# A change to a kernel

A Trainium2 kernel in Tile for eight cores. Each change is traced through the code before it is run; then its result is given, and at the end why.

## The inputs

From the reference program:

~~~python
D_MODEL = 1024
BATCH = 1
SEQ = 1024
DEPTH = 2
GRID_W = 64
CTX_LEN = 256
N_MIXERS = 4
ATT_HEADS = 8
ATT_DK = 64
ATT_DV = 2 * ATT_DK
ATT_QK_WIDTH = ATT_HEADS * 2 * ATT_DK
ATT_WIDTH = ATT_HEADS * ATT_DV
Q_BLOCK = 128
ROPE_BASE = 10000.0
CONF_WIDTH = D_MODEL
CONF_KW = 31
SC_WIDTH = D_MODEL
SC_KW = 3
POOL_WIDTH = D_MODEL
POOL_WINDOWS = (2, 4, 8, 16)
POOL_GROUP = POOL_WIDTH // len(POOL_WINDOWS)
DEEPNORM_ALPHA = (2 * DEPTH) ** 0.25
DEEPNORM_BETA = (8 * DEPTH) ** -0.25
LN_EPS = 1e-5
kernel_name = "hybrid_interleaved_diffusion_block"
_drawn_inputs = setup_float32
def setup_float32(seed: int = 0) -> dict:
    key = jax.random.key(0)
    ks = iter(jax.random.split(key, 64))
    nrm = lambda shape, s: jax.random.normal(next(ks), shape, jnp.float32) * s
    nA, nB, nC, nD = (_layers_of_kind(k) for k in range(N_MIXERS))
    D = D_MODEL
    return {
        "x": nrm((BATCH, SEQ, D), 1.0),
        "c": nrm((BATCH, D), 1.0),
        "ctx": nrm((BATCH, CTX_LEN, D), 1.0),
        "c_ctx": nrm((D,), 1.0),
        "mod_w": nrm((DEPTH, D, 3 * D), D ** -0.5),
        "mod_b": nrm((DEPTH, 3 * D), 0.02),
        "ln_g": 1.0 + nrm((DEPTH, D), 0.05),
        "ln_b": nrm((DEPTH, D), 0.02),
        "attn_w_in": nrm((nA, D, 2 * ATT_QK_WIDTH + 2 * ATT_WIDTH), D ** -0.5),
        "attn_w_out": nrm((nA, ATT_WIDTH, D), ATT_WIDTH ** -0.5 * DEEPNORM_BETA),
        "attn_lambda_q1": nrm((nA, ATT_DK), 0.1),
        "attn_lambda_k1": nrm((nA, ATT_DK), 0.1),
        "attn_lambda_q2": nrm((nA, ATT_DK), 0.1),
        "attn_lambda_k2": nrm((nA, ATT_DK), 0.1),
        "attn_subln_g": 1.0 + nrm((nA, ATT_DV), 0.05),
        "conf_w_in": nrm((nB, D, 3 * CONF_WIDTH), D ** -0.5),
        "conf_dw_w": nrm((nB, CONF_KW, CONF_WIDTH), CONF_KW ** -0.5),
        "conf_dw_b": nrm((nB, CONF_WIDTH), 0.02),
        "conf_ln_g": 1.0 + nrm((nB, CONF_WIDTH), 0.05),
        "conf_ln_b": nrm((nB, CONF_WIDTH), 0.02),
        "conf_w_out": nrm((nB, CONF_WIDTH, D), CONF_WIDTH ** -0.5 * DEEPNORM_BETA),
        "sc_w_in": nrm((nC, D, 4 * SC_WIDTH), D ** -0.5),
        "sc_conv_w": nrm((nC, SC_KW, SC_WIDTH), SC_KW ** -0.5),
        "sc_w_out": nrm((nC, SC_WIDTH, D), SC_WIDTH ** -0.5 * DEEPNORM_BETA),
        "pool_w_in": nrm((nD, D, 2 * POOL_WIDTH), D ** -0.5),
        "pool_w_group": nrm((nD, len(POOL_WINDOWS), POOL_GROUP, POOL_GROUP), POOL_GROUP ** -0.5),
        "pool_scale": 1.0 + nrm((nD, POOL_WIDTH), 0.1),
        "pool_w_out": nrm((nD, POOL_WIDTH, D), POOL_WIDTH ** -0.5 * DEEPNORM_BETA),
    }
def setup_float32(seed=0):
    import zlib
    import numpy as np
    out = dict(_drawn_inputs(seed))
    spreads = {}
    factors = {'mod_b': 5.643,
     'attn_lambda_q1': 200.0,
     'attn_lambda_q2': 45.952,
     'attn_lambda_k2': 23.464,
     'attn_subln_g': 8.0,
     'conf_dw_b': 8.0,
     'conf_ln_g': 8.0,
     'conf_ln_b': 29.984}
    for name, (base, spread) in spreads.items():
        noise = np.random.default_rng([zlib.crc32(name.encode()), seed]).standard_normal(out[name].shape)
        drawn = base * np.exp(spread * noise) if base else spread * noise
        out[name] = __import__('jax').numpy.asarray(drawn.astype(out[name].dtype))
    for name, factor in factors.items():
        out[name] = (out[name] * factor).astype(out[name].dtype)
    return out
def setup_inputs():
    return {k: jnp.asarray(v).astype(jnp.bfloat16) for k, v in setup_float32(0).items()}
~~~

## The kernel

This version passes the check below. Parts that the changes do not touch are left out, as marked.

~~~python
import math
import numpy as np
import ml_dtypes
import concourse.bass as bass
from concourse import mybir
from concourse.libnrt import logical_to_physical_core_id, get_dma_mask_from_physical
BF = mybir.dt.bfloat16
F32 = mybir.dt.float32
AF = mybir.ActivationFunctionType
OP = mybir.AluOpType
AX = mybir.AxisListType
G = [list(range(8))]
W8 = ("core_a", "core_b", "hbm")
ALPHA = math.sqrt(2.0)
EPS = 1e-5
# ... lines 16 to 26 left out
def _consts():
    bf = ml_dtypes.bfloat16
    t = np.arange(1024)
    inv = 1.0 / (10000.0 ** (np.arange(0, 32, 2, dtype=np.float32) / 32))
# ... lines 31 to 51 left out
def kernel(tc, ins, outs):
# ... lines 53 to 60 left out
    with tc.sbuf_pool(name="sb", bufs=1) as sb, tc.sbuf_pool(name="wk", bufs=2) as wk, \
            tc.psum_pool(name="ps", bufs=1) as pp, \
            tc.manual_schedule(engines={mybir.EngineType.PE, mybir.EngineType.DVE, mybir.EngineType.Activation}):
        def S(shape, dt, name, tag=None):
            return sb.tile(shape, dt, name=name, tag=tag or name)
        def big():
            return pp.tile([128, 1024], F32, name="big", tag="big", bufs=2)
        def av(name):
            return pp.tile([128, 512], F32, name=name, tag="av", bufs=3)
        pre = [True]
        def misc(shape, dt):
            if pre[0]:
                return pp.tile(shape, dt, name="avm", tag="av", bufs=3)
            return pp.tile(shape, dt, name="misc", tag="misc", bufs=1)
        ld = nc.sync.dma_start
        xo = S([128, 1024], BF, "xo")
# ... lines 77 to 80 left out
        warm = S([128, 512], BF, "warm")
        nc.vector.memset(warm[:], 0.0)
        mw0 = S([128, 8, 384], BF, "mw0", "mw")
        mb = S([1, 2, 384], BF, "mb")
        nc.scalar.dma_start(out=crow[0:8, :], in_=ins["c"].rearrange("o (k p) -> (o k) p", p=128))
        nc.scalar.dma_start(out=crow[8:16, :], in_=ins["c_ctx"].rearrange("(k p) -> k p", p=128))
        ld(out=xo[:], in_=ins["x"][0])
        ld(out=cb[:], in_=d_cb[:])
        ld(out=co[:], in_=ins["ctx"][0])
        ld(out=mw0[:], in_=ins["mod_w"][0].rearrange("(k p) n -> p k n", p=128))
        ld(out=mb[:], in_=ins["mod_b"].rearrange("(o l) n -> o l n", o=1))
        wact = S([1, 1], F32, "wact")
        nc.scalar.activation(wact[:], warm[0:1, 0:1], AF.Tanh)
        def fill(n):
            fp_ = pp.tile([128, 512], F32, name="fill", tag="misc", bufs=1)
# ... lines 96 to 101 stand in the diff
        ld(out=wa[0][:], in_=wi[:, :, bass.ds(pid * 128, 128)])
        ident = cb[:, 0:128]
        rm = cb[:, 128:256]
        e4 = cb[:, 256:288]
        msk = cb[0:32, 288:292]
        sel = cb[0:32, 292:300]
        onesb = cb[:, 300:428]
        identf = cf[:, 0:128]
        onesf = cf[:, 128:256]
# ... lines 111 to 116 stand in the diff
        def xtr(j):
            tps = pp.tile([128, 2, 160], BF, name="tps", tag="av", bufs=3)
            for i in range(2):
                k = 2 * j + i
                tr(tps[:, i, 0:128], xo[:, 128 * k:128 * k + 128], ident)
# ... lines 122 to 125 left out
        nc.scalar.activation(cth[:], crow[:], AF.Tanh, scale=0.5)
        csl = S([16, 128], BF, "csl")
        nc.vector.scalar_tensor_tensor(csl[:], cth[:], 1.0, crow[:], op0=OP.add, op1=OP.mult)
        ctp = misc([128, 16], BF)
# ... lines 130 to 134 left out
        colev = []
        def modcol(l, mw):
            mps = misc([128, 3, 2], F32)
            for i in range(3):
                cs = slice(128 * i, 128 * i + 128)
                for k in range(8):
                    mm(mps[:, i, :], lhsT=mw[:, k, cs], rhs=cT[:, :, k], start=(i == 0 and k == 0), stop=False, skip_group_check=True)
# ... lines 142 to 148 stand in the diff
        col0 = modcol(0, mw0)
        fill(4)
        mcr = [S([128, 24, 2], F32, f"modc{l}") for l in range(2)]
        with tc.collective(replica_groups=G, shared_outs=[xal[:], mcr[0][:]], sems=5) as cc:
            def agx(j):
                return cc.remote_dma_broadcast_einops(xall[j], xT[:, 2 * j:2 * j + 2, :], remote_sem=cc.sems[j],
                                                      repeat="R p k f -> S p R k f")
            n0 = agx(0)
            nr = cc.remote_dma_broadcast_einops(mcr[0][:].rearrange("p (r i) w -> p r (i w)", i=3), col0[:], remote_sem=cc.sems[4], repeat="R p f -> S p R f")
            cc.wait_inc(cc.sems[4], nr, acquire=[mcr[0][:]], block_collective=True)
            n1, n2, n3 = agx(1), agx(2), agx(3)
            fence0 = cc.wait_inc(cc.sems[0], n0, acquire=[xall[0]])
            cc.wait_inc(cc.sems[1], n1, acquire=[xall[1]])
            cc.wait_inc(cc.sems[2], n2, acquire=[xall[2]])
            fence1 = cc.wait_inc(cc.sems[3], n3, acquire=[xall[3]])
        def after(inst, fence):
            tc.add_manual_dep(inst.ins, fence.ins.name, mybir.DependencyInfo(mybir.DependencyClass.Sync, mybir.DependencyReason.DATA))
        def ldl(fence, **kw):
            after(nc.sync.dma_start(**kw), fence)
        ldl(colev[0], out=wa[1][:], in_=wi[:, :, bass.ds(pid * 128 + 1024, 128)])
        cos = S([128, 1024], BF, "cos")
        sin = S([128, 1024], BF, "sin")
        ldl(fence0, out=cos[:], in_=d_cos[:])
        ldl(fence0, out=sin[:], in_=d_sin[:])
        for j in (2, 3):
            ldl(fence0, out=wvz[:, :, 128 * (j - 2):128 * (j - 2) + 128], in_=wi[:, :, bass.ds(pid * 128 + j * 1024, 128)])
        mw1 = S([128, 8, 384], BF, "mw1", "mw")
        ldl(fence0, out=cf[:], in_=d_cf[:])
        ldl(fence0, out=mw1[:], in_=ins["mod_w"][1].rearrange("(k p) n -> p k n", p=128))
        wo = S([128, 8, 1024], BF, "wo")
# ... lines 179 to 186 stand in the diff
        ldl(fence0, out=vrow[8:16, :], in_=ins["conf_ln_b"].rearrange("o (k p) -> (o k) p", p=128))
        ldl(fence0, out=vrow[16:24, :], in_=ins["ln_g"][0:1].rearrange("o (k p) -> (o k) p", p=128))
        ldl(fence0, out=vrow[24:32, :], in_=ins["ln_b"][0:1].rearrange("o (k p) -> (o k) p", p=128))
        ldl(fence0, out=vrow[32:33, :], in_=ins["conf_dw_b"][:])
        wcr = S([32, 128], BF, "wcr")
        nc.vector.memset(wcr[:], 0.0)
        ldl(fence0, out=wcr[0:31, :], in_=ins["conf_dw_w"][0])
        W = {}
        wc = []
        rowb = []
        def modcols(l):
            sc = mcr[l]
            nc.vector.tensor_scalar_add(sc[:, 8:16, :], sc[:, 8:16, :], 1.0)
            return sc
        def misc1(shape, dt):
            return pp.tile(shape, dt, name="misc", tag="misc", bufs=1)
        def gate_diag(l, mc):
            gc = S([128, 8], F32, f"gatec{l}")
            nc.vector.tensor_scalar_mul(gc[:], mc[:, 16:24, 0], 1.0 / ALPHA)
            gd = S([128, 8, 128], BF, f"gated{l}", "gated")
            for k in range(8):
                nc.vector.tensor_scalar_mul(gd[:, k, :], ident, gc[:, k:k + 1])
            W["gd", l] = gd
            W["gr", l] = S([128, 1024], BF, f"gater{l}", "gater")
        def gate_mm(l, h):
            ps = misc1([128, 512], F32)
            mm(ps[:], lhsT=onesb, rhs=W["gd", l][:, 4 * h:4 * h + 4, :].rearrange("p a b -> p (a b)"), start=True, stop=True)
            W["gps", l, h] = ps
        def gate_ev(l, h):
            nc.vector.tensor_copy(W["gr", l][:, 512 * h:512 * h + 512], W["gps", l, h][:])
        mc0 = modcols(0)
        hx = [S([128, 1024], BF, f"hx{k}") for k in range(8)]
# ... lines 219 to 223 left out
        def mod_x(k):
# ... lines 225 to 227 left out
            nc.scalar.activation(hc[k][:].rearrange("p (r f) -> p r f", r=8), xa[:, :, k % 2, 128:160], AF.Identity,
                                 scale=mc0[:, 8 + k, 1:2], bias=mc0[:, k, 1:2])
# ... lines 230 to 233 left out
        def evac(which, h):
            t = wk.tile([128, 512], BF, name="qb", bufs=4)
            src = (qk0, qk1)[h][which]
# ... lines 237 to 243 left out
        def rope_sin(which, h):
            _, t1, ps, t2 = qb[which, h]
            nc.vector.tensor_mul(t2[:], ps, sin[:, 512 * h:512 * h + 512])
        def rope_add(which, h):
            _, t1, ps, t2 = qb[which, h]
            nc.vector.tensor_add((qT, kT)[which][:, 512 * h:512 * h + 512], t1[:], t2[:])
        for j in range(4):
            kk = (2 * j, 2 * j + 1)
# ... lines 252 to 262 left out
            if j == 0:
                gate_diag(0, mc0)
                gate_mm(0, 0)
            elif j == 1:
                gate_ev(0, 0)
                gate_mm(0, 1)
            elif j == 2:
                gate_ev(0, 1)
# ... lines 271 to 273 left out
        rope_sin(0, 0)
        rope_sin(1, 0)
        rope_add(0, 0)
        rope_add(1, 0)
        vts = [S([128, 129], BF, f"vt{t}") for t in range(10)]
# ... lines 279 to 298 stand in the diff
                for k in range(8):
                    mm(ps[:, 128 * i:128 * i + 128], lhsT=hc[k][:, 128 * i:128 * i + 128], rhs=wvz[:, k, 0:128],
                       start=(k == 0), stop=(k == 7))
            for i in range(2):
                nc.vector.tensor_copy(vts[8 + i][:, 0:128], ps[:, 128 * i:128 * i + 128])
        def rsqrt_(dst, var, eps):
            n = dst.shape[1]
# ... lines 306 to 326 stand in the diff
            nc.vector.tensor_mul(lpf[:, 1:2], lq[:, 2:3], lq[:, 3:4])
            lps = misc1([128, 2], F32)
            mm(lps[:], lhsT=onesf[0:64, :], rhs=lpf[:], start=True, stop=True)
            le = S([128, 2], F32, "le")
            nc.scalar.activation(le[:], lps[:], AF.Exp)
            nlam = S([128, 1], F32, "nlam")
# ... lines 333 to 349 stand in the diff
                                    in1=msk.unsqueeze(1).unsqueeze(3).to_broadcast([32, 4, 4, 32]), op=OP.mult)
            W["wrep"] = wrep
        def prep_conv2():
            wrep = W["wrep"]
            wps = misc1([128, 32], F32)
            for g in range(4):
                mm(wps[:, 8 * g:8 * g + 8], lhsT=wrep[:, g].rearrange("p s c -> p (s c)"), rhs=sel, start=True, stop=True)
            wcol = S([128, 32], BF, "wcol")
            nc.vector.tensor_copy(wcol[:], wps[:])
# ... lines 359 to 368 stand in the diff
                for k in ks:
                    nc.vector.tensor_mul(w[:, k, :], w[:, k, :], W["gr", l][:])
            return f
        kcps = misc1([128, 256], F32)
        for k in range(8):
            mm(kcps[:], lhsT=wa[1][:, k, :], rhs=hc[k][:], start=(k == 0), stop=(k == 7))
# ... lines 375 to 381 stand in the diff
        pre[0] = False
        yT = S([128, 8, 128], BF, "yT")
        lrs = S([128, 16], F32, "lrs")
        og = S([128, 8, 128], BF, "og")
        rs = S([128, 8], F32, "rs")
        pts = {}
        accs = {}
        def score(s):
            qh, kt = s // 10, s % 10
            sp = big()
            ks = slice(128 * kt, 128 * kt + 128)
            for m in range(2):
                hp = slice(64 * m, 64 * m + 64)
                mm(sp[:, 512 * m:512 * m + 512], lhsT=kT[hp, ks], rhs=qT[hp, 512 * qh:512 * qh + 512], start=True, stop=True)
            p = wk.tile([128, 1024], BF, name="pexp", bufs=4)
            nc.scalar.activation(p[:], sp[:], AF.Exp, scale=0.125)
            pts[s] = p
# ... lines 399 to 402 left out
        def attend(s):
            qh, kt = s // 10, s % 10
# ... lines 405 to 407 left out
            for i in range(8):
                c0 = 512 * (i % 2) + 128 * (i // 2)
                mm(slot(accs[qh], i), lhsT=p[:, c0:c0 + 128], rhs=vts[kt][:], start=(kt == 0 and i in (0, 1, 6)),
                   stop=(kt == 9), skip_group_check=True)
# ... lines 412 to 415 left out
        def rows(qh):
            lr = lrs[:, 8 * qh:8 * qh + 8]
            lr2 = lr.rearrange("p (m q) -> p m q", m=2)
            for b, dst in enumerate((lr[:, 0:3], lr[:, 4:7], lr2[:, :, 3])):
                nc.vector.reciprocal(dst, view(accs[qh], b)[:, :, 128])
            lm = S([128, 4], F32, f"lm{qh}")
            nc.vector.tensor_scalar_mul(lm[:], lr[:, 4:8], W["nlam"][:])
            return lr, lm
# ... lines 424 to 430 stand in the diff
                copies[j](yT[:, 4 * qh + 2 * j:4 * qh + 2 * j + 2, :].rearrange("p a b -> p (a b)"), ptiles[j])
# ... lines 432 to 463 stand in the diff
        def post0c():
            pt = misc1([128, 512], F32)
            diag_t(0, (pt[:, 0:256], pt[:, 256:512]), (nc.vector.tensor_copy, nc.vector.tensor_copy))
        def safe_attention():
            qz = S([128, 2, 128], BF, "qz", "jk0")
            nc.vector.memset(qz[:], 0.0)
            with tc.For_i(0, 8) as qt:
                for m in range(2):
                    hp = slice(64 * m, 64 * m + 64)
                    nc.vector.tensor_copy(qz[hp, m, :], qT[hp, bass.ds(qt * 128, 128)])
                ls = wk.tile([128, 4], F32, name="ls")
                mx = wk.tile([128, 4], F32, name="mxs")
                acc = av("sacc")
                for m in range(2):
                    sa, sc = big(), big()
# ... lines 479 to 490 left out
                    for k2 in range(5):
# ... lines 492 to 497 left out
                        for i in range(2):
                            mm(acc[:, 256 * m:256 * m + 129], lhsT=pT[:, i, :], rhs=vts[2 * k2 + i][:],
                               start=(k2 == 0 and i == 0), stop=(k2 == 4 and i == 1))
                    nc.vector.reciprocal(ls[:, m:m + 1], acc[:, 256 * m + 128:256 * m + 129])
                nc.vector.tensor_mul(ls[:, 2:3], ls[:, 1:2], W["nlam"][:])
                t0 = wk.tile([128, 128], F32, name="st0", tag="t0", bufs=4)
                nc.vector.tensor_scalar_mul(t0[:], acc[:, 0:128], ls[:, 0:1])
                oo = wk.tile([128, 128], F32, name="so", tag="t0", bufs=4)
                nc.vector.scalar_tensor_tensor(oo[:], acc[:, 256:384], ls[:, 2:3], t0[:], op0=OP.mult, op1=OP.add)
                jk = wk.tile([128, 128], F32, name="sjk", tag="jk")
                nc.vector.scalar_tensor_tensor(jk[:], oo[:], 1.0 / 128, oo[:], op0=OP.mult, op1=OP.mult, accum_out=ls[:, 3:4])
                rr = wk.tile([128, 4], F32, name="srs")
                rsqrt_(rr[:, 0:1], ls[:, 3:4], EPS)
                nc.vector.scalar_tensor_tensor(og[:, bass.ds(qt, 1), :].rearrange("p a b -> p (a b)"), oo[:], rr[:, 0:1],
                                               gz[:, bass.ds(qt, 1), :].rearrange("p a b -> p (a b)"), op0=OP.mult, op1=OP.mult)
            nc.vector.memset(rs[:], 1.0)
            tp = misc([128, 4, 128], BF)
# ... lines 515 to 556 stand in the diff
        wact2 = S([1, 1], F32, "wact2")
        nc.scalar.activation(wact2[:], warm[0:1, 0:1], AF.Silu)
# ... lines 559 to 568 stand in the diff
        W["wco"] = wco
        g1r = S([128, 1024], BF, "ln_g1", "cos")
# ... lines 571 to 586 stand in the diff
        rst0 = S([128, 1], F32, "rst0")
        rsqrt_(rst0[:], mv0[:, 1:2], EPS / (ALPHA * ALPHA))
# ... lines 589 to 634 stand in the diff
                dst = u4[32 * s:32 * s + 32, :, 15 - s:15 - s + 1024].rearrange("c g (R f) -> c g R f", R=8)
                n += cc.remote_dma_broadcast_einops(dst, uT[:], remote_sem=cc.sems[0],
# ... lines 637 to 643 stand in the diff
                c0 = 2048 + 128 * (4 * j + i)
                for k in range(8):
# ... lines 646 to 671 stand in the diff
            n = cc.remote_dma_broadcast_einops(ct[:], cv[:], remote_sem=cc.sems[0], rearrange="R p S f -> S p R f")
            n2 = cc.remote_dma_broadcast_einops(sta[:], stl[:], remote_sem=cc.sems[1], rearrange="R p S f -> S p R f")
            cc.wait_inc(cc.sems[1], n2, acquire=[sta[:]])
# ... lines 675 to 732 stand in the diff
            for arm in tc.SwitchCoreId([mybir.EngineType.Pool], n=128):
                me_ = arm.logical % 8
                base = arm.logical - me_
                ph = logical_to_physical_core_id(base)
                msk_ = get_dma_mask_from_physical(int(arm), ph)
                if me_ == 0:
                    cc.wait_entry_barrier(synchronizes=[wo[:]])
                    tot = sum(bin(get_dma_mask_from_physical(logical_to_physical_core_id(base + r), ph)).count("1")
                              for r in range(1, 8))
                    for i in range(NP):
                        cc.wait_inc(cc.sems[i], tot, acquire=[wo[:, :, CW * i:CW * i + CW]])
                else:
                    for i in range(NP):
                        cs = slice(CW * i, CW * i + CW)
                        cc.remote_dma(wo[:, me_, cs], xf[:, cs], remote_sem=cc.sems[i], pid=ph % 8,
                                      routing_id=arm.pa.rid, dma_engine_mask=msk_)
        nc.scalar.dma_start(out=out[0, 0:128, :], in_=xf[:])
        for i in range(NP):
            cs = slice(CW * i, CW * i + CW)
            nc.sync.dma_start(out=out[0, 128:1024, cs].rearrange("(r p) f -> p r f", p=128), in_=wo[:, 1:8, cs])
~~~

## The check

Each version is built for the chip and then run in the instruction-level simulator with its race detector on. The run must end, and the outputs must be finite and agree with the reference within bounds. A version can fail by a data race, a semaphore race, a deadlock, NaN or inf, wrong values, a read of memory that it has not written, or a refusal by the build. The simulator fills memory that was never written with NaN and refuses most reads of bytes that still belong to an earlier tile. Tile gives a tile its slot at its first write; tiles of one tag take their slots in the order in which the code first writes them, while other ready work may be reordered; a deadlock over slots is found when the kernel is built.

## Change 1, to the kernel above

~~~diff
--- before.py
+++ after.py
@@ -96,6 +96,10 @@
             for _ in range(n):
                 nc.tensor.matmul(fp_[:], lhsT=warm[:, 0:128], rhs=warm[:], start=True, stop=True)
         fill(5)
+        def fill_big(n):
+            fp_ = big()
+            for _ in range(n):
+                nc.tensor.matmul(fp_[:, 0:512], lhsT=warm[:, 0:128], rhs=warm[:], start=True, stop=True)
         wi = ins["attn_w_in"][0].rearrange("(k p) n -> p k n", p=128)
         wvz = S([128, 8, 256], BF, "wvz")
         wa = [S([128, 8, 128], BF, f"wa{j}") for j in range(2)]
@@ -111,6 +115,8 @@
         mm = nc.tensor.matmul
         negh = S([128, 1], F32, "negh")
         nc.gpsimd.memset(negh[:], -0.5)
+        inv = S([128, 1], BF, "inv")
+        nc.gpsimd.memset(inv[:], 1.0 / 1024)
         def tr(o, i, idn):
             mm(o, lhsT=i, rhs=idn, start=True, stop=True, is_transpose=True)
         xT = S([128, 8, 160], BF, "xT")
@@ -142,7 +148,7 @@
                 lastmm = mm(mps[:, i, :], lhsT=mb[0:1, l, cs], rhs=onesb[0:1, 0:2], start=False, stop=True, skip_group_check=True)
             col = S([128, 6], F32, f"mcol{l}")
             colev.append(lastmm)
-            nc.vector.tensor_copy(col[:].rearrange("p (a b) -> p a b", a=3), mps[:])
+            (nc.scalar.copy if l else nc.vector.tensor_copy)(col[:].rearrange("p (a b) -> p a b", a=3), mps[:])
             return col
         for j in range(1, 4):
             xtr(j)
@@ -179,8 +185,8 @@
         lq = S([64, 4], BF, "lq")
         for j, n in enumerate(["attn_lambda_q1", "attn_lambda_k1", "attn_lambda_q2", "attn_lambda_k2"]):
             ldl(fence0, out=lq[:, j:j + 1], in_=ins[n].rearrange("o p -> p o"))
-        sg = S([128, 128], BF, "sg")
-        ldl(fence0, out=sg[:], in_=ins["attn_subln_g"][0].partition_broadcast(128))
+        sg = S([128, 1], BF, "sg")
+        ldl(fence0, out=sg[:], in_=ins["attn_subln_g"].rearrange("o p -> p o"))
         ldl(fence0, out=wo[:], in_=ins["attn_w_out"][0].rearrange("(k p) n -> p k n", p=128))
         vrow = S([33, 128], BF, "vrow")
         ldl(fence0, out=vrow[0:8, :], in_=ins["conf_ln_g"].rearrange("o (k p) -> (o k) p", p=128))
@@ -279,20 +285,24 @@
         for t in range(10):
             nc.gpsimd.memset(vts[t][:, 128:129], 1.0)
         gz = S([128, 8, 128], F32, "gz")
-        sg4 = S([128, 128], F32, "sg4")
         def pv(t):
             ps = misc1([128, 128], F32)
             for k in range(8):
                 mm(ps[:], lhsT=hx[k][:, 128 * t:128 * t + 128], rhs=wvz[:, k, 0:128], start=(k == 0), stop=(k == 7))
             nc.vector.tensor_copy(vts[t][:, 0:128], ps[:])
+        def pz_mm(t, ps):
+            for k in range(8):
+                mm(ps, lhsT=hx[k][:, 128 * t:128 * t + 128], rhs=wvz[:, k, 128:256], start=(k == 0), stop=(k == 7))
+        def pz_th(t, ps):
+            th = wk.tile([128, 128], F32, name="thz", bufs=4)
+            nc.scalar.activation(th[:], ps, AF.Tanh, scale=0.5)
+            return th
+        def pz_gz(t, ps, th):
+            nc.vector.scalar_tensor_tensor(gz[:, t, :], th[:], 1.0, ps, op0=OP.add, op1=OP.mult)
         def pz(t):
             ps = misc1([128, 128], F32)
-            for k in range(8):
-                mm(ps[:], lhsT=hx[k][:, 128 * t:128 * t + 128], rhs=wvz[:, k, 128:256], start=(k == 0), stop=(k == 7))
-            th = wk.tile([128, 128], F32, name="th")
-            nc.scalar.activation(th[:], ps[:], AF.Tanh, scale=0.5)
-            nc.vector.scalar_tensor_tensor(gz[:, t, :], th[:], 1.0, ps[:], op0=OP.add, op1=OP.mult)
-            nc.gpsimd.tensor_tensor(out=gz[:, t, :], in0=gz[:, t, :], in1=sg4[:], op=OP.mult)
+            pz_mm(t, ps[:])
+            pz_gz(t, ps[:], pz_th(t, ps[:]))
         def vctx():
             ps = misc1([128, 256], F32)
             for i in range(2):
@@ -306,21 +316,19 @@
             ve = wk.tile([128, 4], F32, name="ve")
             nc.vector.tensor_scalar_add(ve[:, 0:n], var, eps)
             nc.gpsimd.tensor_tensor(out=dst, in0=ve[:, 0:n], in1=negh[:].to_broadcast([128, n]), op=OP.pow)
-        def prep_mod1():
-            col1 = modcol(1, mw1)
-            with tc.collective(replica_groups=G, shared_outs=[mcr[1][:]], sems=1) as cc:
-                n = cc.remote_dma_broadcast_einops(mcr[1][:].rearrange("p (r i) w -> p r (i w)", i=3), col1[:],
-                                                   remote_sem=cc.sems[0], repeat="R p f -> S p R f")
-                cc.wait_inc(cc.sems[0], n, acquire=[mcr[1][:]])
-            wci = ins["conf_w_in"][0].rearrange("(k p) n -> p k n", p=128)
-            for k in range(8):
-                w = S([128, 3072], BF, f"wc{k}")
-                ldl(colev[1], out=w[:], in_=wci[:, k, :])
-                wc.append(w)
-            for nm in ("ln_g", "ln_b"):
-                t = S([128, 1024], BF, f"{nm}0")
-                ldl(colev[1], out=t[:], in_=ins[nm][0].partition_broadcast(128))
-                rowb.append(t)
+        wci = ins["conf_w_in"][0].rearrange("(k p) n -> p k n", p=128)
+        for k in range(8):
+            w = S([128, 3072], BF, f"wc{k}")
+            ldl(fence0, out=w[:], in_=wci[:, k, :])
+            wc.append(w)
+        for nm in ("ln_g", "ln_b"):
+            t = S([128, 1024], BF, f"{nm}0")
+            ldl(fence0, out=t[:], in_=ins[nm][0].partition_broadcast(128))
+            rowb.append(t)
+        def fold_sg():
+            sgc = S([128, 1], F32, "sgc")
+            nc.vector.tensor_scalar_mul(sgc[:], sg[:], 0.4)
+            nc.vector.tensor_scalar_mul(W["gr", 0][:], W["gr", 0][:], sgc[:])
         def prep_lambda():
             lpf = S([64, 2], F32, "lpf")
             nc.vector.tensor_mul(lpf[:, 0:1], lq[:, 0:1], lq[:, 1:2])
@@ -333,17 +341,21 @@
             nc.vector.scalar_tensor_tensor(nlam[:], le[:, 1:2], -0.2, le[:, 0:1], op0=OP.add, op1=OP.subtract)
             W["nlam"] = nlam
         def prep_vec():
-            mc1 = modcols(1)
             vps = misc1([128, 33], BF)
             tr(vps[:], vrow[:], cb[0:33, 0:33])
             vcol = S([128, 33], F32, "vcol")
             nc.vector.tensor_copy(vcol[:], vps[:])
+            W["vcol"] = vcol
+        def prep_mod1():
+            mc1 = modcols(1)
+            vcol = W["vcol"]
             acol = S([128, 8], F32, "acol")
             bcol = S([128, 8], F32, "bcol")
             nc.vector.tensor_mul(acol[:], vcol[:, 16:24], mc1[:, 8:16, 0])
             nc.vector.tensor_mul(bcol[:], vcol[:, 24:32], mc1[:, 8:16, 0])
             nc.vector.tensor_add(bcol[:], bcol[:], mc1[:, 0:8, 0])
-            W["mc1"], W["vcol"], W["acol"], W["bcol"] = mc1, vcol, acol, bcol
+            W["acol"], W["bcol"] = acol, bcol
+            gate_diag(1, mc1)
         def prep_conv():
             wrep = S([32, 4, 4, 32], BF, "wrep")
             nc.vector.tensor_tensor(out=wrep[:], in0=wcr[:].rearrange("p (g c) -> p g c", g=4).unsqueeze(2).to_broadcast([32, 4, 4, 32]),
@@ -359,10 +371,7 @@
             w4 = S([128, 32, 32], BF, "w4")
             nc.gpsimd.tensor_tensor(out=w4[:], in0=wcol[:].unsqueeze(2).to_broadcast([128, 32, 32]),
                                     in1=e4.unsqueeze(1).to_broadcast([128, 32, 32]), op=OP.mult)
-            u4 = S([128, 4, 1056], BF, "u4", "mw")
-            nc.gpsimd.memset(u4[:, :, 0:16], 0.0)
-            nc.gpsimd.memset(u4[:, :, 1036:1056], 0.0)
-            W["w4"], W["u4"] = w4, u4
+            W["w4"] = w4
         def gfold(l, key, ks):
             def f():
                 w = wo if l == 0 else W["wco"]
@@ -375,7 +384,6 @@
         nc.scalar.copy(kT[:, 1024:1280], kcps[:])
         rope_mm(1, 1, av("rk1")[:])
         rope_mm(0, 1, av("rq1")[:])
-        nc.gpsimd.tensor_scalar_mul(sg4[:], sg[:], 0.4)
         rope_sin(1, 1)
         rope_sin(0, 1)
         pv(0)
@@ -424,7 +432,10 @@
         def diag_t(qh, ptiles, copies):
             dg = wk.tile([128, 4, 128], BF, name="dg", bufs=1)
             for i in range(4):
-                nc.vector.tensor_scalar_mul(dg[:, i, :], ident, rs[:, 4 * qh + i:4 * qh + i + 1])
+                if qh == 1 and i % 2:
+                    nc.scalar.activation(dg[:, i, :], ident, AF.Copy, scale=rs[:, 4 * qh + i:4 * qh + i + 1])
+                else:
+                    nc.vector.tensor_scalar_mul(dg[:, i, :], ident, rs[:, 4 * qh + i:4 * qh + i + 1])
                 t = ptiles[i // 2]
                 mm(t[:, 128 * (i % 2):128 * (i % 2) + 128], lhsT=og[:, 4 * qh + i, :], rhs=dg[:, i, :], start=True, stop=True)
             for j in range(2):
@@ -432,32 +443,36 @@
         def combine(qh):
             lr, lm = rows(qh)
             if qh == 1:
+                pz_mm(4, W["pz", 4])
                 inr = S([128, 16], F32, "inr")
                 nc.vector.tensor_scalar(inr[:], lrs[:], LR_HI, None, op0=OP.is_lt)
                 cnt = S([128, 1], F32, "cnt")
                 nc.vector.scalar_tensor_tensor(inr[:], lrs[:], LR_LO, inr[:], op0=OP.is_gt, op1=OP.mult, accum_out=cnt[:])
                 W["gps"] = misc1([1, 1], F32)
                 mm(W["gps"][:], lhsT=cnt[:], rhs=onesf[:, 0:1], start=True, stop=True)
+                for t in range(5, 8):
+                    pz_mm(t, W["pz", t])
             W["o", qh] = S([128, 4, 128], F32, f"o{qh}")
             for i in range(4):
                 t0 = wk.tile([128, 128], F32, name="t0", bufs=4)
                 nc.scalar.activation(t0[:], slot(accs[qh], 2 * i)[:, 0:128], AF.Copy, scale=lr[:, i:i + 1])
                 nc.vector.scalar_tensor_tensor(W["o", qh][:, i, :], slot(accs[qh], 2 * i + 1)[:, 0:128], lm[:, i:i + 1], t0[:],
                                                op0=OP.mult, op1=OP.add)
-        def sumsq(qh, act=()):
-            W["ss", qh] = S([128, 4], F32, f"ss{qh}")
-            for i in range(4):
-                o = W["o", qh][:, i, :]
-                jk = wk.tile([128, 128], F32, name="jk")
-                if i in act:
-                    nc.scalar.activation(jk[:], o, AF.Square, scale=1.0 / math.sqrt(128.0), accum_out=W["ss", qh][:, i:i + 1])
-                else:
-                    nc.vector.scalar_tensor_tensor(jk[:], o, 1.0 / 128, o, op0=OP.mult, op1=OP.mult,
-                                                   accum_out=W["ss", qh][:, i:i + 1])
+        def sumsq(qh, i, act=False):
+            if i == 0:
+                W["ss", qh] = S([128, 4], F32, f"ss{qh}")
+            o = W["o", qh][:, i, :]
+            jk = wk.tile([128, 128], F32, name="jk")
+            if act:
+                nc.scalar.activation(jk[:], o, AF.Square, scale=1.0 / math.sqrt(128.0), accum_out=W["ss", qh][:, i:i + 1])
+            else:
+                nc.vector.scalar_tensor_tensor(jk[:], o, 1.0 / 128, o, op0=OP.mult, op1=OP.mult,
+                                               accum_out=W["ss", qh][:, i:i + 1])
         def gated(qh, i, e):
             e.tensor_tensor(out=og[:, 4 * qh + i, :], in0=W["o", qh][:, i, :], in1=gz[:, 4 * qh + i, :], op=OP.mult)
         def post0b():
-            sumsq(0)
+            for i in range(4):
+                sumsq(0, i)
             rsqrt_(rs[:, 0:4], W["ss", 0][:], EPS)
             for i in range(4):
                 gated(0, i, nc.gpsimd)
@@ -515,42 +530,56 @@
             for i in range(4):
                 tr(tp[:, i, :], og[:, i, :], ident)
             nc.vector.tensor_copy(yT[:, 0:4, :], tp[:])
-        hooks = {s: [lambda s=s: pv(s + 1)] for s in range(7)}
+        hooks = {s: [lambda s=s: pv(s + 3)] for s in range(5)}
         hooks[0] += [lambda: rope_add(1, 1), lambda: rope_add(0, 1)]
-        post = {3: prep_mod1}
-        hooks[7] = [vctx]
-        hooks[8] = [prep_lambda, prep_conv]
-        hooks[9] = [prep_conv2]
-        hooks[13] = [gfold(0, 0, (0,))]
-        hooks[14] = [post0b]
-        hooks[15] = [gfold(0, 0, (1, 2))]
-        hooks[16] = [post0c, gfold(0, 0, (3,))]
-        hooks[17] = [gfold(0, 0, (4, 5))]
-        hooks[18] = [prep_vec]
-        hooks[19] = [gfold(0, 0, (6, 7))]
+        hooks[2] += [fold_sg]
+        hooks[5] = [vctx]
+        hooks[6] = [lambda: pz(0), prep_lambda, gfold(0, 0, (0,))]
+        hooks[7] = [lambda: pz(1), prep_conv, gfold(0, 0, (1,))]
+        hooks[8] = [lambda: pz(2), prep_conv2, gfold(0, 0, (2,))]
+        hooks[9] = [lambda: pz(3)]
+        hooks[11] = [gfold(0, 0, (3,))]
+        hooks[12] = [post0b, gfold(0, 0, (4,))]
+        hooks[13] = [gfold(0, 0, (5,))]
+        hooks[14] = [post0c]
+        hooks[15] = [gfold(0, 0, (6,))]
+        hooks[16] = [prep_vec, gfold(0, 0, (7,))]
         score(0)
         score(1)
+        pv(1)
+        pv(2)
         for s in range(20):
-            if 10 <= s < 18:
-                pz(s - 10)
-            if s < 18:
+            if s < 18 and s % 2 == 0:
                 score(s + 2)
+                score(s + 3)
             for f in hooks.get(s, ()):
                 f()
             attend(s)
-            if s in post:
-                post[s]()
             if s == 9:
                 combine(0)
+        zt = [big(), big()]
+        for t in range(4, 8):
+            W["pz", t] = zt[(t - 4) // 2][:, 512 * (t % 2):512 * (t % 2) + 128]
         combine(1)
         flag = S([1, 1], mybir.dt.int32, "flag")
+        ths = {t: pz_th(t, W["pz", t]) for t in (4, 5)}
         nc.scalar.copy(flag[:], W["gps"][:])
-        sumsq(1, (0, 1))
-        for i in range(3):
-            gated(1, i, nc.gpsimd)
+        for t in (4, 5):
+            pz_gz(t, W["pz", t], ths[t])
+        sumsq(1, 0, True)
+        ths[6] = pz_th(6, W["pz", 6])
+        sumsq(1, 1, True)
+        sumsq(1, 2)
+        sumsq(1, 3)
+        ths[7] = pz_th(7, W["pz", 7])
+        gated(1, 0, nc.gpsimd)
+        gated(1, 1, nc.gpsimd)
+        pz_gz(6, W["pz", 6], ths[6])
         rsqrt_(rs[:, 4:8], W["ss", 1][:], EPS)
+        pz_gz(7, W["pz", 7], ths[7])
+        gated(1, 2, nc.vector)
         gated(1, 3, nc.vector)
-        fill(10)
+        col1 = modcol(1, mw1)
         fv = nc.values_load(flag[0:1, 0:1], min_val=0, max_val=NSUM)
         with tc.If(fv < NSUM):
             safe_attention()
@@ -559,10 +588,16 @@
         pt1 = [big(), big()]
         diag_t(1, [t[:, 0:256] for t in pt1], (nc.vector.tensor_copy, nc.scalar.copy))
         yA = S([128, 8, 128], BF, "yA", "xT")
-        with tc.collective(replica_groups=G, shared_outs=[yA[:]], sems=1) as cc:
+        with tc.collective(replica_groups=G, shared_outs=[yA[:], mcr[1][:]], sems=2) as cc:
+            n1 = cc.remote_dma_broadcast_einops(mcr[1][:].rearrange("p (r i) w -> p r (i w)", i=3), col1[:],
+                                                remote_sem=cc.sems[1], repeat="R p f -> S p R f")
             n = cc.remote_dma_broadcast_einops(yA[:], yT[:], remote_sem=cc.sems[0], rearrange="R p S f -> S p R f")
+            cc.wait_inc(cc.sems[1], n1, acquire=[mcr[1][:]])
             fence3 = cc.wait_inc(cc.sems[0], n, acquire=[yA[:]])
-        vcol, acol, bcol, w4, u4 = W["vcol"], W["acol"], W["bcol"], W["w4"], W["u4"]
+        u4 = S([128, 4, 1056], BF, "u4", "mw")
+        nc.gpsimd.memset(u4[:, :, 0:16], 0.0)
+        nc.gpsimd.memset(u4[:, :, 1036:1056], 0.0)
+        vcol, w4 = W["vcol"], W["w4"]
         g0r, b0r = rowb
         wco = S([128, 8, 1024], BF, "wco", "xal")
         ldl(fence3, out=wco[:], in_=ins["conf_w_out"][0].rearrange("(k p) n -> p k n", p=128))
@@ -571,16 +606,24 @@
         b1r = S([128, 1024], BF, "ln_b1", "sin")
         ldl(fence3, out=g1r[:], in_=ins["ln_g"][1].partition_broadcast(128))
         ldl(fence3, out=b1r[:], in_=ins["ln_b"][1].partition_broadcast(128))
-        xps = [av("xp0"), av("xp1")]
+        GR = ((0, 512), (512, 384), (896, 128))
+        xps = [av(f"xp{g}") for g in range(3)]
+        for ps, (c0, n) in zip(xps, GR):
+            mm(ps[:, 0:n], lhsT=ident, rhs=xo[:, c0:c0 + n], start=True, stop=False)
+        fill(3)
+        prep_mod1()
+        acol, bcol = W["acol"], W["bcol"]
+        st0 = S([128, 3, 6], F32, "st0")
+        for g, (ps, (c0, n)) in enumerate(zip(xps, GR)):
+            for k in range(8):
+                mm(ps[:, 0:n], lhsT=yA[:, k, :], rhs=wo[:, k, c0:c0 + n], start=False, stop=(k == 7))
+            nc.vector.bn_stats(st0[:, g, :], ps[:, 0:n])
+        fill(4)
+        tps2 = [big(), big()]
+        W["gps1"] = misc1([128, 512], F32), tps2[1]
         for h in range(2):
-            mm(xps[h][:], lhsT=ident, rhs=xo[:, 512 * h:512 * h + 512], start=True, stop=False)
-        fill(3)
-        st0 = S([128, 2, 6], F32, "st0")
-        for h in range(2):
-            for k in range(8):
-                mm(xps[h][:], lhsT=yA[:, k, :], rhs=wo[:, k, 512 * h:512 * h + 512], start=False, stop=(k == 7))
-            nc.vector.bn_stats(st0[:, h, :], xps[h][:])
-        fill(7)
+            mm(W["gps1"][h][:, 0:512], lhsT=onesb, rhs=W["gd", 1][:, 4 * h:4 * h + 4, :].rearrange("p a b -> p (a b)"),
+               start=True, stop=True)
         mv0 = S([128, 2], F32, "mv0")
         nc.vector.bn_aggr(mv0[:], st0[:])
         nmu0 = S([128, 1], F32, "nmu0")
@@ -589,46 +632,45 @@
         nc.vector.tensor_scalar_mul(nmu0[:], mv0[:, 0:1], -1.0)
         xc = [S([128, 512], BF, f"xc{h}", f"wa{h}") for h in range(2)]
         nc.scalar.activation(xc[0][:], xps[0][:], AF.Identity, bias=nmu0[:])
-        nc.vector.tensor_scalar(xc[1][:], xps[1][:], mv0[:, 0:1], None, op0=OP.subtract)
+        nc.vector.tensor_scalar(xc[1][:, 0:384], xps[1][:, 0:384], mv0[:, 0:1], None, op0=OP.subtract)
+        nc.scalar.activation(xc[1][:, 384:512], xps[2][:, 0:128], AF.Identity, bias=nmu0[:])
         dg0 = S([128, 128], BF, "dg0")
         nc.vector.tensor_scalar_mul(dg0[:], ident, rst0[:])
         h1 = [S([128, 128], BF, f"h1_{k}") for k in range(8)]
-        tps2 = [big(), big()]
+        tb = (tps2[0][:, 0:256], tps2[0][:, 512:768], xps[0][:, 0:256], xps[1][:, 0:256])
         for k in range(8):
-            mm(tps2[k % 2][:, 128 * (k // 2):128 * (k // 2) + 128], lhsT=xc[k // 4][:, 128 * (k % 4):128 * (k % 4) + 128],
-               rhs=dg0[:], start=(k < 2), stop=True, skip_group_check=True)
+            mm(tb[k // 2][:, 128 * (k % 2):128 * (k % 2) + 128], lhsT=xc[k // 4][:, 128 * (k % 4):128 * (k % 4) + 128],
+               rhs=dg0[:], start=(k % 2 == 0), stop=True, skip_group_check=True)
         for k in range(8):
-            src = tps2[k % 2][:, 128 * (k // 2):128 * (k // 2) + 128]
-            if k % 2:
+            src = tb[k // 2][:, 128 * (k % 2):128 * (k % 2) + 128]
+            if (k // 2) % 2:
                 nc.scalar.activation(h1[k][:], src, AF.Identity, scale=acol[:, k:k + 1], bias=bcol[:, k:k + 1])
             else:
                 nc.vector.tensor_scalar(h1[k][:], src, acol[:, k:k + 1], bcol[:, k:k + 1], op0=OP.mult, op1=OP.add)
+        for h in range(2):
+            nc.vector.tensor_copy(W["gr", 1][:, 512 * h:512 * h + 512], W["gps1"][h][:, 0:512])
+        gfold(1, 1, range(4))()
         x1 = S([128, 1024], BF, "x1", "hx1")
         for h in range(2):
             nc.scalar.activation(x1[:, 512 * h:512 * h + 512], xc[h][:], AF.Copy, scale=rst0[:])
         nc.gpsimd.tensor_tensor(out=x1[:], in0=x1[:], in1=g0r[:], op=OP.mult)
         nc.gpsimd.tensor_tensor(out=x1[:], in0=x1[:], in1=b0r[:], op=OP.add)
         uT = S([128, 8, 128], BF, "uT", "hx2")
-        gate_diag(1, W["mc1"])
         for j in range(2):
             ga = av("ga")
             gg = av("gg")
             for dst, base in ((gg, 1024), (ga, 0)):
-                for i in range(4):
-                    c0 = base + 128 * (4 * j + i)
-                    for k in range(8):
-                        mm(dst[:, 128 * i:128 * i + 128], lhsT=wc[k][:, c0:c0 + 128], rhs=h1[k][:], start=(k == 0), stop=(k == 7))
-            if j == 0:
-                gate_mm(1, 0)
+                for k in range(8):
+                    for i in range(4):
+                        c0 = base + 128 * (4 * j + i)
+                        mm(dst[:, 128 * i:128 * i + 128], lhsT=wc[k][:, c0:c0 + 128], rhs=h1[k][:],
+                           start=(k == 0 and i == 0), stop=(k == 7), skip_group_check=True)
             th = wk.tile([128, 512], F32, name="thg", tag="th")
             nc.scalar.activation(th[:], gg[:], AF.Tanh, scale=0.5)
             nc.vector.scalar_tensor_tensor(uT[:, 4 * j:4 * j + 4, :].rearrange("p a b -> p (a b)"), th[:], 1.0, ga[:],
                                            op0=OP.add, op1=OP.mult)
             if j == 0:
-                gate_ev(1, 0)
-                gate_mm(1, 1)
-                gate_ev(1, 1)
-                gfold(1, 1, range(3))()
+                gfold(1, 1, range(4, 8))()
         with tc.collective(replica_groups=G, shared_outs=[u4[:]], sems=1) as cc:
             n = 0
             for s in range(4):
@@ -637,7 +679,6 @@
                                                     rearrange="R (g c) S f -> S c g R f", sizes={"g": 4})
             cc.wait_inc(cc.sems[0], n, acquire=[u4[:]])
         zs = S([128, 8, 128], BF, "zs", "hx3")
-        gfold(1, 1, range(3, 8))()
         for j in range(2):
             gg = av("zz")
             for i in range(4):
@@ -646,26 +687,25 @@
                     mm(gg[:, 128 * i:128 * i + 128], lhsT=wc[k][:, c0:c0 + 128], rhs=h1[k][:], start=(k == 0), stop=(k == 7))
             nc.scalar.activation(zs[:, 4 * j:4 * j + 4, :].rearrange("p a b -> p (a b)"), gg[:], AF.Silu)
         cv = S([128, 8, 128], BF, "cv", "hx4")
-        for h in range(2):
+        sq = S([128, 8, 128], BF, "sq", "hx6")
+        stp = misc1([128, 8, 2], F32)
+        for t0_, n in ((0, 512), (512, 256), (768, 256)):
             cps = av("conv")
-            if h == 0:
-                sq = S([128, 8, 128], BF, "sq", "hx6")
             for j in range(8):
                 for g in range(4):
-                    mm(cps[32 * g:32 * g + 32, :], lhsT=w4[:, 8 * g + j, :], rhs=u4[:, g, 512 * h + 4 * j:512 * h + 4 * j + 512],
+                    mm(cps[32 * g:32 * g + 32, 0:n], lhsT=w4[:, 8 * g + j, :], rhs=u4[:, g, t0_ + 4 * j:t0_ + 4 * j + n],
                        start=(j == 0), stop=(j == 7), tile_position=(0, 32 * g), skip_group_check=True)
-            hs = slice(4 * h, 4 * h + 4)
-            nc.scalar.activation(cv[:, hs, :].rearrange("p a b -> p (a b)"), cps[:], AF.Identity, bias=vcol[:, 32:33])
+            hs = slice(t0_ // 128, (t0_ + n) // 128)
+            nc.scalar.activation(cv[:, hs, :].rearrange("p a b -> p (a b)"), cps[:, 0:n], AF.Identity, bias=vcol[:, 32:33])
             nc.vector.tensor_mul(sq[:, hs, :], cv[:, hs, :], cv[:, hs, :])
-        fill(4)
-        stp = misc([128, 8, 2], F32)
+        fill_big(3)
         for k in range(8):
             for a, src in enumerate((cv, sq)):
-                mm(stp[:, k, a:a + 1], lhsT=src[:, k, :], rhs=onesb[:, 0:1], start=(k == 0 and a == 0), stop=True,
+                mm(stp[:, k, a:a + 1], lhsT=src[:, k, :], rhs=inv[:], start=(k == 0 and a == 0), stop=True,
                    skip_group_check=True)
         stl = S([128, 8, 2], F32, "stl")
         nc.vector.tensor_copy(stl[:], stp[:])
-        fill(5)
+        fill_big(5)
         ct = S([128, 8, 128], BF, "ct", "hx5")
         sta = S([128, 8, 2], F32, "sta")
         with tc.collective(replica_groups=G, shared_outs=[ct[:], sta[:]], sems=2) as cc:
@@ -675,58 +715,66 @@
             cc.wait_inc(cc.sems[0], n, acquire=[ct[:]])
         me = S([128, 2], F32, "me")
         nc.vector.tensor_reduce(me[:], sta[:].rearrange("p r a -> p a r"), axis=AX.X, op=OP.add)
+        meb = S([128, 1], BF, "meb")
+        nc.scalar.copy(meb[:], me[:, 0:1])
         nm2 = S([128, 1], F32, "nm2")
-        nc.vector.scalar_tensor_tensor(nm2[:], me[:, 0:1], -1.0 / 1024 / 1024, me[:, 0:1], op0=OP.mult, op1=OP.mult)
+        nc.vector.scalar_tensor_tensor(nm2[:], me[:, 0:1], -1.0, me[:, 0:1], op0=OP.mult, op1=OP.mult)
         va = S([128, 1], F32, "va")
-        nc.vector.scalar_tensor_tensor(va[:], me[:, 1:2], 1.0 / 1024, nm2[:], op0=OP.mult, op1=OP.add)
-        rst = S([128, 2], F32, "rst")
-        rsqrt_(rst[:, 0:1], va[:], EPS)
-        nc.vector.scalar_tensor_tensor(rst[:, 1:2], me[:, 0:1], -1.0 / 1024, rst[:, 0:1], op0=OP.mult, op1=OP.mult)
-        bps = misc([128, 256], F32)
-        for a in range(2):
-            mm(bps[:, 128 * a:128 * a + 128], lhsT=rst[:, a:a + 1].to_broadcast([128, 128]), rhs=identf, start=(a == 0),
-               stop=True, skip_group_check=True)
-        bst = S([128, 2, 128], BF, "bst")
-        nc.vector.tensor_copy(bst[:].rearrange("p a b -> p (a b)"), bps[:])
+        nc.vector.scalar_tensor_tensor(va[:], me[:, 1:2], EPS, nm2[:], op0=OP.add, op1=OP.add)
+        rst = S([128, 1], BF, "rst")
+        nc.gpsimd.tensor_tensor(out=rst[:], in0=va[:], in1=negh[:], op=OP.pow)
+        bps = [misc1([128, 128], F32), big()]
+        bst = [S([128, 128], BF, f"bst{a}") for a in range(2)]
         y2 = S([128, 8, 128], BF, "y2", "hx7")
         n1 = S([128, 8, 128], BF, "n1", "wvz")
         thv = S([128, 8, 128], BF, "thv", "gz")
-        fps = [av("fp0"), av("fp1")]
-        for h in range(2):
-            mm(fps[h][:], lhsT=ident, rhs=x1[:, 512 * h:512 * h + 512], start=True, stop=False)
-        fill(6)
+        fps = [av(f"fp{g}") for g in range(3)]
+        mm(bps[0][:], lhsT=meb[:].to_broadcast([128, 128]), rhs=ident, start=True, stop=True)
+        nc.scalar.copy(bst[0][:], bps[0][:])
+        for ps, (c0, n) in zip(fps, GR):
+            mm(ps[:, 0:n], lhsT=ident, rhs=x1[:, c0:c0 + n], start=True, stop=False)
         for h in range(2):
             sl = slice(4 * h, 4 * h + 4)
-            nc.vector.tensor_mul(n1[:, sl, :], ct[:, sl, :], bst[:, 0:1, :].to_broadcast([128, 4, 128]))
-            nc.vector.tensor_add(n1[:, sl, :], n1[:, sl, :], bst[:, 1:2, :].to_broadcast([128, 4, 128]))
-            for k in range(4 * h, 4 * h + 4):
-                nc.vector.tensor_scalar(n1[:, k, :], n1[:, k, :], vcol[:, k:k + 1], vcol[:, 8 + k:9 + k], op0=OP.mult, op1=OP.add)
-            nc.scalar.activation(thv[:, sl, :], n1[:, sl, :], AF.Silu)
+            nc.vector.tensor_sub(n1[:, sl, :], ct[:, sl, :], bst[0][:].unsqueeze(1).to_broadcast([128, 4, 128]))
+        mm(bps[1][:, 0:128], lhsT=rst[:].to_broadcast([128, 128]), rhs=ident, start=True, stop=True)
+        nc.scalar.copy(bst[1][:], bps[1][:, 0:128])
+        fill(8)
         for h in range(2):
             sl = slice(4 * h, 4 * h + 4)
+            nc.vector.tensor_mul(n1[:, sl, :], n1[:, sl, :], bst[1][:].unsqueeze(1).to_broadcast([128, 4, 128]))
+            for k in range(4 * h, 4 * h + 4):
+                nc.scalar.activation(thv[:, k, :], n1[:, k, :], AF.Silu, scale=vcol[:, k:k + 1], bias=vcol[:, 8 + k:9 + k])
+        for q in range(4):
+            sl = slice(2 * q, 2 * q + 2)
             nc.vector.tensor_mul(y2[:, sl, :], thv[:, sl, :], zs[:, sl, :])
-        for kk in (range(4), range(4, 8)):
-            for h in range(2):
-                sl = slice(512 * h, 512 * h + 512)
-                for k in kk:
-                    mm(fps[h][:], lhsT=y2[:, k, :], rhs=wco[:, k, sl], start=False, stop=(k == 7))
-        st1 = S([128, 2, 6], F32, "st1")
-        for h in range(2):
-            nc.vector.bn_stats(st1[:, h, :], fps[h][:])
+        for q in range(3):
+            for ps, (c0, n) in zip(fps, GR):
+                for k in ((0, 1), (2, 3), (4, 5, 6, 7))[q]:
+                    mm(ps[:, 0:n], lhsT=y2[:, k, :], rhs=wco[:, k, c0:c0 + n], start=False, stop=(k == 7))
+        st1 = S([128, 3, 6], F32, "st1")
+        for g, (ps, (c0, n)) in enumerate(zip(fps, GR)):
+            nc.vector.bn_stats(st1[:, g, :], ps[:, 0:n])
         mv1 = S([128, 2], F32, "mv1")
         nc.vector.bn_aggr(mv1[:], st1[:])
         rst1 = S([128, 1], F32, "rst1")
         rsqrt_(rst1[:], mv1[:, 1:2], EPS / (ALPHA * ALPHA))
+        nmu1 = S([128, 1], F32, "nmu1")
+        nc.vector.tensor_scalar_mul(nmu1[:], mv1[:, 0:1], -1.0)
         xf = S([128, 1024], BF, "xf", "asb")
         tf = S([128, 512], F32, "tf", "hx2")
+        xh = S([128, 512], BF, "xh", "hx3")
         nc.vector.scalar_tensor_tensor(tf[:], fps[0][:], mv1[:, 0:1], g1r[:, 0:512], op0=OP.subtract, op1=OP.mult)
-        nmr1 = S([128, 1], F32, "nmr1")
-        nc.vector.scalar_tensor_tensor(nmr1[:], mv1[:, 0:1], -1.0, rst1[:], op0=OP.mult, op1=OP.mult)
-        nc.vector.scalar_tensor_tensor(xf[:, 0:512], tf[:], rst1[:], b1r[:, 0:512], op0=OP.mult, op1=OP.add)
-        xh = S([128, 512], BF, "xh", "hx3")
-        nc.scalar.activation(xh[:], fps[1][:], AF.Identity, scale=rst1[:], bias=nmr1[:])
-        nc.vector.tensor_mul(xh[:], xh[:], g1r[:, 512:1024])
-        nc.vector.tensor_add(xf[:, 512:1024], xh[:], b1r[:, 512:1024])
+        nc.scalar.activation(xh[:, 0:384], fps[1][:, 0:384], AF.Identity, bias=nmu1[:])
+        nc.scalar.activation(xh[:, 384:512], fps[2][:, 0:128], AF.Identity, bias=nmu1[:])
+        for q in range(2):
+            cs = slice(256 * q, 256 * q + 256)
+            nc.scalar.activation(xh[:, cs], xh[:, cs], AF.Copy, scale=rst1[:])
+            nc.vector.scalar_tensor_tensor(xf[:, cs], tf[:, cs], rst1[:], b1r[:, cs], op0=OP.mult, op1=OP.add)
+        for q in range(2):
+            cs = slice(256 * q, 256 * q + 256)
+            co_ = slice(512 + 256 * q, 768 + 256 * q)
+            nc.vector.tensor_mul(xh[:, cs], xh[:, cs], g1r[:, co_])
+            nc.vector.tensor_add(xf[:, co_], xh[:, cs], b1r[:, co_])
         NP = 4
         CW = 1024 // NP
         with tc.collective(replica_groups=G, shared_outs=[wo[:]], sems=NP) as cc:
~~~

### Trace

1. The hunks in diff order.
 - `fill_big`: warm matmuls into tag `big`.
 - `inv`: BF [128,1], 1/1024.
 - `modcol`: evacuation on ScalarE for l=1.
 - `sg`: from a broadcast [128,128] to a [128,1] column; `sg4` goes.
 - `pz`: split into `pz_mm`, `pz_th`, `pz_gz`, with `thz` bufs=4.
 - `wc` and `rowb` loads hang on `fence0`; `fold_sg` is new; `prep_mod1` loses its collective and takes over part of `prep_vec`; `u4` moves later.
 - `diag_t`: ScalarE for odd i at qh=1.
 - `combine(1)`: runs the last four `pz_mm`; `sumsq` goes per index.
 - Hooks and score issue: reordered.
 - `mcr[1]`: joins the `yA` collective.
 - `xps` and `fps`: three column groups (GR); `tb`, `gps1`, conv thirds, new layer-norm broadcast, new tail.

2. Hooks: is every value tile written before its attend? `pv(0)` stands earlier, `pv(1)` and `pv(2)` before the loop. Trip s=0 runs `pv(3)`, s=4 runs `pv(7)`, s=5 runs `vctx` for vts 8 and 9. `attend(8)` comes later, so each write leads. For kT, s=0 issues scores 2 and 3 (columns 256 to 511) before `rope_add(1, 1)`; score 4 needs columns from 512 and is issued at s=2. qT's second half is first read by score 10.

3. Do pair-issued scores lock up? `big` has two slots. Scores 0 and 1 fill them; scores 2 and 3 wait for exps 0 and 1, which need only `pexp` slots. Exp 4 needs slot 0 back from `attend(0)`; on PE that stands before score 4, issued at s=2. Middle trip s=8: scores 10 and 11, with attends 6 and 7 already queued. Last, s=16: scores 18 and 19. No later instruction is needed by an earlier one.

4. The `sg` move. Formerly gz held (1+tanh)·z·0.4·sg. Now `W["gr", 0]` is scaled per partition by 0.4·sg, and `gfold` multiplies `wo[p,k,:]`. Row p of each head block is value channel p of 128, so the factor lands on the right row. `fold_sg` is in hook 2; the first `gfold(0, ...)` is in hook 6. Indices 0 to 7 appear once each, in hooks 6, 7, 8, 11, 12, 13, 15 and 16. `safe_attention` uses the same gz, so both arms agree.

5. The late pz. `zt` is two big tiles. t=4 takes zt[0] columns 0:128, t=5 columns 512:640, t=6 and 7 likewise in zt[1]: four tiles, four 2 KiB banks. The Trainium skill's PSUM page says a first matmul clears bits over its whole bank; each bank holds one group. Slots come free after exps 18 and 19. gz[4..7] are written by `pz_gz` before `gated(1, i, ...)` for the same i, and all before the `If`.

6. `jk` has two slots: ScalarE writes i=0 and 1, VectorE i=2 and 3. VectorE i=2 waits for ScalarE i=0, which needs `o` from the earlier combine; ScalarE in between needs `pz_mm(6)`, already on PE. `pz_gz(6)` on VectorE follows `ths[6]`, which waits for no later VectorE work. It drains.

7. `modcol(1, mw1)` takes misc after `flag` has read `W["gps"]`; its ScalarE copy reads PSUM and writes SBUF, which is legal. `col1` exists before the `If`. In the collective, `n1` feeds `cc.sems[1]` and `n` feeds `cc.sems[0]`, each with its own wait: one kind of increment per semaphore. `mcr[1]` is in `shared_outs`, acquired, and first touched by `modcols(1)` in `prep_mod1`, after it. `u4` shares tag `mw` with mw1; its memsets are now written after modcol's matmuls, so the old tile's readers precede them, and the u4 collective lists `u4` as shared.

8. Does the loop name `n` spoil a count? It is overwritten in the GR loops and conv loop, but `n = 0` opens the u4 collective and the ct collective assigns `n` anew. `n1` becomes a tile only after its wait.

9. LN0. GR gives 512+384+128=1024. av has three slots, all xps. bn_stats runs on unequal groups; six numbers per group go to `bn_aggr`. Whether it weighs by count the Trainium skill does not say; this remains a value risk, without a printed line against it. `xc` covers 0:512, then 384 and 128 columns: complete.

10. `tb`: tps2[0] bank 0, tps2[0] bank 1, xps[0], xps[1]; `start=(k % 2 == 0)` clears once per bank. Writing xps[0] follows reads by bn_stats and `xc[0]`, which Tile orders within the tile. `gps1` is misc plus tps2[1], disjoint from these. gd and gr come from `gate_diag(1, mc1)` inside `prep_mod1`, before the matmuls. No fill stands between gps1's write and its copies. `gfold(1, 1, range(4))` follows both copies; 4..7 follow at j=0.

11. GLU loop, now k outside i: start only at k=0, i=0. The other i at k=0 find cleared bits and overwrite; k=1..7 add. The page's first idiom for shared banks fits, since columns are disjoint.

12. Conv thirds: last trip reads 768+28+256=1052, below 1056. hs is 0:4, 4:6, 6:8. Four g groups sit in separate quadrants. `stp` gets its misc slot at first write, after the conv; `fill_big` uses the other tag.

13. Norm. `inv` is exact in BF; the sum over eight cores gives the mean and E[x²]. va = E[x²]+EPS−mean². The broadcast matmul gives out[m,n]=meb[n], both operands BF. `bps` is misc and big; `fill(8)` takes misc after `bst[0]` reads it. n1=(ct−mean)·rst, then Silu with scale g and bias b equals the old formula. Rounding the mean and rst to BF is about 2^-9 relative, like the old BF `bst`.

14. Tail. y2 is written in pairs; the three matmul rounds cover k 0 to 7 in each group, with x1 as the start. `xh` reuses zs's tag after the y2 multiplies read it; (fps−mean)·rst1·g+b is built for all 1024 columns. xf parts are 0:256, 256:512, 512:768, 768:1024.

15. Operands: gpsimd `pow` works in SBUF only; ScalarE Copy with a pointer scale is legal. Each VectorE instruction has at most one PSUM tensor. Space grows by about 2 KiB for `thz`, less what sg and sg4 give back.

16. Weighing: no order, slot or bank fault was found. The riskiest access is the matmul writes of `tb` into xps[0] and xps[1]; the earlier `xc` reads of the same tiles, which Tile orders ahead, close it. The leftover risk is unequal bn_stats groups or BF rounding. The forecast is a pass.

Verdict before the run: it passes the check (chance of passing: 79 in 100).

### Result

The version passed the check.

## Why change 1 passed

A near version deadlocked:

~~~text
concourse.bass_interp.DeadlockException: Deadlock detected!
Tile fill_1289 (needed by I-1290, InstMatmult from kernel.py::97) is waiting for a slot of tag 'misc' of pool 'ps' (bufs=1); all of that tag's slots are held by misc_1286.
If the tiles on a line above must be live at the same time, raise bufs= for their tag or give some of them another tag.
Core 0, ins I-1291, InstMatmult from kernel.py::97 deadlocked waiting for instruction I-1290, InstMatmult from kernel.py::97 to start in instruction I-1291
Core 0, ins I-1292, InstMatmult from kernel.py::97 deadlocked waiting for instruction I-1291, InstMatmult from kernel.py::97 to start in instruction I-1292
[cut]
~~~

From that version to this one:

~~~diff
--- before.py
+++ after.py
@@ -619,4 +619,5 @@
                 mm(ps[:, 0:n], lhsT=yA[:, k, :], rhs=wo[:, k, c0:c0 + n], start=False, stop=(k == 7))
             nc.vector.bn_stats(st0[:, g, :], ps[:, 0:n])
+        fill(4)
         tps2 = [big(), big()]
         W["gps1"] = misc1([128, 512], F32), tps2[1]
@@ -624,5 +625,4 @@
             mm(W["gps1"][h][:, 0:512], lhsT=onesb, rhs=W["gd", 1][:, 4 * h:4 * h + 4, :].rearrange("p a b -> p (a b)"),
                start=True, stop=True)
-        fill(4)
         mv0 = S([128, 2], F32, "mv0")
         nc.vector.bn_aggr(mv0[:], st0[:])
~~~

The place that could most easily have broken is tag `misc` (bufs=1), which `fill` and `W["gps1"][0]` share. In the passing version `fill(4)` stands before `W["gps1"] = misc1([128, 512], F32), tps2[1]`. The fill tile is written and done with before the gate matmul first writes `gps1`. The slot that `gps1` then takes frees after the late copies `nc.vector.tensor_copy(W["gr", 1][:, 512 * h:512 * h + 512], W["gps1"][h][:, 0:512])`, and the next `misc` tile, `stp`, is written after them.

In the near version `fill(4)` stood after the gate matmuls. The message names the pair of tiles: `fill_1289` waits for the slot held by `misc_1286`, which is `gps1`'s first half, since every other fill stands unchanged in the version that passed. That half is read by the first of the two copies, which stand after the `tb` transposes and the `h1` evacuations. On PE under manual order the fill stands ahead of the `tb` matmuls; `h1` needs those, and the copies come behind `h1` on VectorE. So the fill waits for a copy that waits, through VectorE's order, for matmuls behind the fill. The lines shown are only the slot and PE lines; the rest of the cycle is read from the code.

The rule, a one-slot tag needing its holder's last access, read or write, before the next first write, comes from the message and Tile's slot rule.

On a chip. No chip run of this version is shown, and a pass in the simulator leaves that open.

The trace in hindsight. The forecast was right. Step 10 decided it: "No fill stands between gps1's write and its copies", which is exactly the line order that differs from the near version; it did not spell out the PE and VectorE cycle. Step 16 ranked the `tb` writes into `xps` as riskiest instead of this slot.

Step 13 is false in "`bps` is misc and big; `fill(8)` takes misc after `bst[0]` reads it" only if the copy came later; it stands before, so it holds. Step 15's "about 2 KiB for `thz`" recounts: four slots of 128 fp32, 512 bytes each, 2 KiB. 

Step 9 rested on a guess about `bn_aggr` and unequal groups; the pass settles that for the simulator's check only.

To carry over. When a warm-up fill shares a one-slot PSUM tag with a tile read late, check that no fill is written between that tile's first write and its last read, following both the PE and VectorE order.
